# A change to a kernel

A Trainium2 kernel in Tile. Each change is traced through the code before it is run; then its result is given, and at the end why.

## The inputs

From the reference program:

~~~python
D_MODEL = 1024
BATCH = 1
SEQ = 1024
DEPTH = 1
N_META = 16
D_MIX = D_MODEL
D_ATTN = D_MIX // 2
D_CONV = D_MIX - D_ATTN
ATTN_HEADS = 4
HEAD_DIM = D_ATTN // (2 * ATTN_HEADS)
V_HEAD_DIM = 2 * HEAD_DIM
ROPE_DIM = HEAD_DIM // 4
ROPE_THETA = 500000.0
CONV_WIDTH = 31
D_FF = 4 * D_MODEL
Q_BLOCK = 128
EPS = 1e-6
N_Q_COLS = ATTN_HEADS * 2 * HEAD_DIM
N_K_COLS = ATTN_HEADS * 2 * HEAD_DIM
N_V_COLS = ATTN_HEADS * V_HEAD_DIM
N_C_COLS = 2 * D_CONV
D_IN = N_Q_COLS + N_K_COLS + N_V_COLS + N_C_COLS
kernel_name = "hymba_diffattn_conformer_hybrid"
_drawn_inputs = setup_inputs
def setup_inputs(seed: int = 0) -> dict:
    key = jax.random.key(seed)
    ks = jax.random.split(key, 20)
    f = jnp.float32
    n = lambda k, shape, s: (jax.random.normal(k, shape, f) * s).astype(f)
    return {
        "x": n(ks[0], (BATCH, SEQ, D_MODEL), 1.0),
        "meta_tokens": n(ks[1], (N_META, D_MODEL), 1.0),
        "norm1_gain": 1.0 + n(ks[2], (DEPTH, D_MODEL), 0.02),
        "w_in": n(ks[3], (DEPTH, D_MODEL, D_IN), D_MODEL ** -0.5),
        "q_norm_gain": 1.0 + n(ks[4], (DEPTH, HEAD_DIM), 0.02),
        "k_norm_gain": 1.0 + n(ks[5], (DEPTH, HEAD_DIM), 0.02),
        "lambda_q1": n(ks[6], (DEPTH, HEAD_DIM), 0.1),
        "lambda_k1": n(ks[7], (DEPTH, HEAD_DIM), 0.1),
        "lambda_q2": n(ks[8], (DEPTH, HEAD_DIM), 0.1),
        "lambda_k2": n(ks[9], (DEPTH, HEAD_DIM), 0.1),
        "subln_gain": 1.0 + n(ks[10], (DEPTH, V_HEAD_DIM), 0.02),
        "conv_w": n(ks[11], (DEPTH, CONV_WIDTH, D_CONV), CONV_WIDTH ** -0.5),
        "conv_b": n(ks[12], (DEPTH, D_CONV), 0.02),
        "conv_ln_gain": 1.0 + n(ks[13], (DEPTH, D_CONV), 0.02),
        "conv_ln_bias": n(ks[14], (DEPTH, D_CONV), 0.02),
        "w_out": n(ks[15], (DEPTH, D_MIX, D_MODEL), D_MIX ** -0.5),
        "norm2_gain": 1.0 + n(ks[16], (DEPTH, D_MODEL), 0.02),
        "w_up": n(ks[17], (DEPTH, D_MODEL, D_FF), D_MODEL ** -0.5),
        "w_down": n(ks[18], (DEPTH, D_FF, D_MODEL), D_FF ** -0.5),
    }
def setup_inputs(seed=0):
    import zlib
    import numpy as np
    out = dict(_drawn_inputs(seed))
    spreads = {}
    factors = {'norm1_gain': 2.851,
     'q_norm_gain': 6.126,
     'k_norm_gain': 5.251,
     'lambda_q1': 4.294,
     'lambda_k2': 8.0,
     'subln_gain': 5.054,
     'conv_b': 4.123,
     'conv_ln_gain': 6.486,
     'conv_ln_bias': 7.658,
     'norm2_gain': 3.51}
    for name, (base, spread) in spreads.items():
        noise = np.random.default_rng([zlib.crc32(name.encode()), seed]).standard_normal(out[name].shape)
        drawn = base * np.exp(spread * noise) if base else spread * noise
        out[name] = __import__('jax').numpy.asarray(drawn.astype(out[name].dtype))
    for name, factor in factors.items():
        out[name] = (out[name] * factor).astype(out[name].dtype)
    return out
~~~

## The kernel

This version passes the check below. Parts that the changes do not touch are left out, as marked.

~~~python
import math
from contextlib import ExitStack
import concourse.bass as bass
import concourse.tile as tile
from concourse import mybir
from concourse.masks import make_identity
from concourse._compat import with_exitstack
F32 = mybir.dt.float32
F32R = mybir.dt.float32r
BF16 = mybir.dt.bfloat16
AF = mybir.ActivationFunctionType
ALU = mybir.AluOpType
AX = mybir.AxisListType
P = 128
D = 1024
NT = 8
NMETA = 16
# ... lines 18 to 24 stand in the diff
NSLOT = 7
MASKED = -1e30
# ... lines 27 to 33 stand in the diff
    tc: tile.TileContext,
    x: bass.AP,
    meta: bass.AP,
    w_in: bass.AP,
    q_gain: bass.AP,
    k_gain: bass.AP,
    lams: bass.AP,
    cols: bass.AP,
    taps: bass.AP,
    rope: bass.AP,
    ngains: bass.AP,
    w_out: bass.AP,
    w_up: bass.AP,
    w_down: bass.AP,
    out: bass.AP,
):
    nc = tc.nc
    V, S, T, G = nc.vector, nc.scalar, nc.tensor, nc.gpsimd
    cp = ctx.enter_context(tc.tile_pool(name="cp", bufs=1))
# ... lines 53 to 61 stand in the diff
        return sp.tile(shape, dt, tag="tmp", name=name, bufs=4)
# ... lines 63 to 69 stand in the diff
    ident = cp.tile([P, P], F32, tag="ident", name="ident")
    make_identity(nc, ident)
    identb = cp.tile([P, P], BF16, tag="identb", name="identb")
    V.tensor_copy(identb, ident)
    maskb = cp.tile([P, P], BF16, tag="maskb", name="maskb")
    G.memset(maskb, 0.0)
    G.affine_select(out=maskb, in_=maskb, compare_op=ALU.is_ge, fill=MASKED, base=0,
# ... lines 77 to 104 stand in the diff
    cv_pool = tc.tile_pool(name="cv_pool", bufs=1, side="right", reuse_waits="tile")
    cvp = cv_pool.__enter__()
    xm = cp.tile([P, 2, 8, NMETA], F32R, tag="xm", name="xm")
    mraw = slot([NMETA, D], F32, "mraw")
    nc.sync.dma_start(mraw, meta)
    xs = [slot([P, 4, D], F32, f"xs{g}") for g in range(2)]
    for t in range(2):
        nc.sync.dma_start(xs[0][:, t, :], x[t * P:(t + 1) * P, :])
    gains = cp.tile([P, 2, 8], F32, tag="gains", name="gains")
    nc.sync.dma_start(gains, ngains)
    xT = []
    for c in range(4):
        xT.append(slot([P, 2, 8, 260], F32R, f"xT{c}"))
    def xcol(t):
        return 4 + P * (t % 2)
    def norm_tile(src, parts, dst):
        ss = small([P, 1], "ss")
# ... lines 122 to 129 stand in the diff
                k = hf * 4 + q
                T.transpose(bank[:, q, :parts], src[:, k * P:(k + 1) * P], ident[:parts, :parts])
            dst(hf, bank)
    def meta_dst(hf, bank):
        split(xm[:, 0, 4 * hf:4 * hf + 4, :], xm[:, 1, 4 * hf:4 * hf + 4, :], bank[:, :, :NMETA])
    norm_tile(mraw, NMETA, meta_dst)
# ... lines 136 to 139 left out
    def x_tile(t):
        def tok_dst(hf, bank):
            c0 = xcol(t)
            split(xT[t // 2][:, 0, 4 * hf:4 * hf + 4, c0:c0 + P],
                  xT[t // 2][:, 1, 4 * hf:4 * hf + 4, c0:c0 + P], bank)
        norm_tile(xs[t // 4][:, t % 4, :], P, tok_dst)
    x_tile(0)
    x_tile(1)
    wu = [load_in(3)]
    for t in range(2, 8):
        nc.sync.dma_start(xs[t // 4][:, t % 4, :], x[t * P:(t + 1) * P, :])
    for t in range(2, 8):
# ... lines 152 to 182 stand in the diff
    V.tensor_tensor(out=lpr, in0=lraw[:, 0:2, :], in1=lraw[:, 2:4, :], op=ALU.mult)
    lsum = cp.tile([P, 2], F32, tag="lsum", name="lsum")
    V.tensor_reduce(lsum, lpr, axis=AX.X, op=ALU.add)
    lexp = cp.tile([P, 2], F32, tag="lexp", name="lexp")
    S.activation(lexp, lsum, AF.Exp)
# ... lines 188 to 214 stand in the diff
            pu = []
            for ag in range(2):
                ps = pa.tile([P, 512], F32, tag="mm", name="pu")[:, :260]
                f0 = 256 * jj + P * ag
                for k in range(8):
                    wk = w[k // 4]
                    three(ps, (wk[:, 0, k % 4, f0:f0 + P], wk[:, 1, k % 4, f0:f0 + P]),
                          (xT[c][:, 0, k, :], xT[c][:, 1, k, :]), k == 0, k == 7)
# ... lines 223 to 236 stand in the diff
            else:
                c0 = xcol(t)
                st = (xT[t // 2][:, 0, k, c0:c0 + P], xT[t // 2][:, 1, k, c0:c0 + P])
            wk = w[k // 4]
            three(ps, st, (wk[:, 0, k % 4, :], wk[:, 1, k % 4, :]), k == 0, k == 7)
        return ps
    def sumsq(ps, n):
        ss = small([P, 8], "ss8")
        for g in range(8):
            junk = sp.tile([P, HD], BF16, tag="junk", name="junk3", bufs=2)
            S.activation(junk[:n], ps[:, g * HD:(g + 1) * HD], AF.Square, accum_out=ss[:n, g:g + 1])
        return ss
    def rope_inplace(v, tab, tt, n):
        m1 = tmp([P, 2, 8, 16], F32, "rot")
        for ab in range(2):
            V.tensor_tensor(out=m1[:n, ab], in0=v[:, :, 0:16],
# ... lines 253 to 275 stand in the diff
            ktf = kt.bitcast(F32).rearrange("p h b d -> p (h b d)")
# ... lines 277 to 347 stand in the diff
        qt_lo = qt[:, 256:384].rearrange("p (c d) -> p c d", c=2)
        S.activation(qt_dup, qsrc.unsqueeze(2).broadcast_to([P, 2, 2, HD]), AF.Copy)
        V.tensor_tensor(out=qt_lo, in0=qsrc, in1=qt_dup[:, :, 0, :].bitcast(F32), op=ALU.subtract)
        qtf = qt.bitcast(F32)
# ... lines 352 to 447 stand in the diff
        for h in range(NH):
            T.transpose(bank[:, h, :], osb[:, h, :], ident)
        mt = ma[i // 4]
        cs = slice((i % 4) * P, (i % 4) * P + P)
# ... lines 452 to 459 stand in the diff
        else:
            ps = pool.tile([P, 512], F32, tag="mm", name="po")
        cs = slice((t % 4) * P, (t % 4) * P + P)
        src = m[t // 4]
        for e in range(4):
            three(ps, (src[:, 0, e, cs], src[:, 1, e, cs]), (w[:, 0, e, :], w[:, 1, e, :]), e == 0, e == 3)
        return ps
# ... lines 467 to 521 stand in the diff
        cs = slice((t % 4) * P, (t % 4) * P + P)
        if t % 4 == 3:
            hn[t // 4] = [slot([P, 2, 4, 512], F32R, f"hn{t // 4}{kf}") for kf in range(2)]
        ss = small([P, 1], "ss")
# ... lines 526 to 543 stand in the diff
    def load_up(b):
        return [load_half(w_up[512 * hf:512 * hf + 512, 512 * b:512 * b + 512], f"wup{hf}",
                          gains[:, 1, 4 * hf:4 * hf + 4]) for hf in range(2)]
    def load_down(b):
        return [load_half(w_down[512 * b:512 * b + 512, 512 * nh:512 * nh + 512], f"wdn{nh}",
                          pool=aux if nh else None) for nh in range(2)]
    wup = load_up(0)
    wdn = load_down(0)
# ... lines 552 to 558 stand in the diff
                for k in range(8):
                    w = wup[k // 4]
                    mv = hn[c][k // 4]
                    three(ps, (w[:, 0, k % 4, f * P:(f + 1) * P], w[:, 1, k % 4, f * P:(f + 1) * P]),
                          (mv[:, 0, k % 4, :], mv[:, 1, k % 4, :]), k == 0, k == 7)
                r = tmp([P, 512], F32, "r")
                S.activation(r, ps, AF.Relu)
                V.tensor_tensor(out=r, in0=r, in1=r, op=ALU.mult)
                split(dst[:, 0, f, :], dst[:, 1, f, :], r)
# ... lines 568 to 570 left out
        for t in reversed(range(NT)):
            hv = h2[t // 4][:, t % 4, :]
            src = at[t // 4]
            cs = slice((t % 4) * P, (t % 4) * P + P)
            for nh in range(2):
                ps = pcm.tile([P, 512], F32, tag="mm", name="pd")
                for f in range(4):
                    three(ps, (src[:, 0, f, cs], src[:, 1, f, cs]), (wdn[nh][:, 0, f, :], wdn[nh][:, 1, f, :]),
                          f == 0, f == 3)
                hs = hv[:, 512 * nh:512 * nh + 512]
                V.tensor_tensor(out=hs, in0=hs, in1=ps, op=ALU.add)
                if b == NB - 1:
                    nc.sync.dma_start(out[t * P:(t + 1) * P, 512 * nh:512 * nh + 512], hs)
        wdn = nwdn
def kernel(**inputs):
# ... lines 586 to 589 left out
    w_in = f["w_in"][0]
# ... lines 591 to 597 left out
    wu = w_in[:, 1536:].reshape(D, 2, 4, P).transpose(0, 2, 1, 3).reshape(D, 1024)
    w_all = np.concatenate([w_in[:, :1536], wu], axis=1)
    ngains = np.stack([f["norm1_gain"][0].reshape(8, P).T, f["norm2_gain"][0].reshape(8, P).T], axis=1)
    cols = np.zeros((P, 4, 4), np.float32)
    for n, name in enumerate(("conv_b", "conv_ln_gain", "conv_ln_bias")):
        cols[:, :, n] = f[name][0].reshape(4, P).T
    cols[:, 0, 3] = f["subln_gain"][0]
    taps = f["conv_w"][0].reshape(TAPS, 4, P).transpose(2, 1, 0)
    arrs = [
        ("x", f["x"][0]),
        ("meta", f["meta_tokens"]),
        ("w_in", w_all),
# ... lines 610 to 616 left out
        ("w_out", f["w_out"][0]),
        ("w_up", f["w_up"][0]),
        ("w_down", f["w_down"][0]),
    ]
    nc = bacc.Bacc("TRN2", target_bir_lowering=False, num_devices=1, dynamic_dma_scratch_size=512)
    arrays, args = {}, []
    for name, a in arrs:
        a = np.ascontiguousarray(a)
# ... lines 625 to 631 stand in the diff
~~~

## The check

Each version is built for the chip and then run in the instruction-level simulator with its race detector on. The run must end, and the outputs must be finite and agree with the reference within bounds. A version can fail by a data race, a semaphore race, a deadlock, NaN or inf, wrong values, a read of memory that it has not written, or a refusal by the build. The simulator fills memory that was never written with NaN and refuses most reads of bytes that still belong to an earlier tile. Tile gives a tile its slot at its first write; tiles of one tag take their slots in the order in which the code first writes them, while other ready work may be reordered; a deadlock over slots is found when the kernel is built.

## Change 1, to the kernel above

~~~diff
--- before.py
+++ after.py
@@ -18,7 +18,6 @@
 NPOS = NMETA + NT * P
 NH = 4
 HD = 64
-LAG = 14
 TAPS = 31
 NF = 4096
 EPS = 1e-6
@@ -27,7 +26,23 @@
 LATER = -200000
 LOOK = 2
 UQB = 3
-FIN = 2
+FIN = 3
+VPOS = 3
+SPOS = 6
+APOS = 1
+CACT = [-4] * 4 + [-1, -1, 0, 0]
+VBANK = "xsxsxxxxx"
+C0 = 2
+CS = 1.0
+W0 = 17
+AOUT = (21, 21, 22, 23, 24, 25, 26, 27, 28, 29, 31, 32)
+KLAG = 1
+KACT = False
+YD = 3
+LNS = (0, 1, 2, 3)
+CSP = 3
+BLAG = 1
+PRI = -150
 @with_exitstack
 def hybrid_layer_kernel(
     ctx: ExitStack,
@@ -53,9 +68,9 @@
     sp = ctx.enter_context(tc.tile_pool(name="sp", bufs=3))
     big = ctx.enter_context(tc.tile_pool(name="big", bufs=NSLOT))
     dr = ctx.enter_context(tc.tile_pool(name="dr", bufs=1, space=bass.MemoryType.DRAM))
+    trp = ctx.enter_context(tc.tile_pool(name="trp", bufs=2, space=bass.MemoryType.PSUM))
     ps_a = tc.tile_pool(name="ps_a", bufs=6, space=bass.MemoryType.PSUM, reuse_waits="tile")
     pa = ps_a.__enter__()
-    tr = [pa, "tr", 2]
     def slot(shape, dt, name):
         return big.tile(shape, dt, tag="slot", name=name)
     def tmp(shape, dt, name):
@@ -63,7 +78,8 @@
     def small(shape, name, bufs=2):
         return sp.tile(shape, F32, tag=name, name=name, bufs=bufs)
     def tr_bank(name):
-        return tr[0].tile([P, 4, P], F32, tag=tr[1], name=name, bufs=tr[2])
+        return trp.tile([P, 4, P], F32, tag="tr", name=name)
+    RS = G
     warm = cp.tile([P, 1], F32, tag="warm", name="warm")
     G.memset(warm, 0.0)
     S.activation(warm, warm, AF.Exp)
@@ -77,28 +93,31 @@
                     pattern=[[-1, P]], channel_multiplier=1)
     mhalf = cp.tile([P, 8], F32, tag="mhalf", name="mhalf")
     G.memset(mhalf, -0.5)
-    def rsqrt_of(dst, ss, scale, n, parts=P):
-        ms = small([P, 8], "ms", 4)
-        G.tensor_scalar(ms[:parts, :n], ss, scale, EPS, ALU.mult, ALU.add)
-        G.tensor_tensor(out=dst, in0=ms[:parts, :n], in1=mhalf[:parts, :n], op=ALU.pow)
+    def rsqrt_of(dst, ss, eps):
+        parts, n = ss.shape
+        ms = small([P, 8], "ms", 4)[:parts, :n]
+        RS.tensor_scalar(ms, ss, eps, None, ALU.add)
+        G.tensor_tensor(out=dst, in0=ms, in1=mhalf[:parts, :n], op=ALU.pow)
     def split(hi, lo, src):
         S.activation(hi, src, AF.Copy)
         V.tensor_tensor(out=lo, in0=src, in1=hi.bitcast(F32), op=ALU.subtract)
+    def load_row(w, src, k, gain=None):
+        raw = sp.tile([P, 512], F32, tag="raw", name="raw", bufs=4)
+        nc.sync.dma_start(raw, src[k * P:(k + 1) * P, :])
+        if gain is None:
+            split(w[:, 0, k, :], w[:, 1, k, :], raw)
+        else:
+            g = gain[:, k:k + 1]
+            S.activation(w[:, 0, k, :], raw, AF.Identity, scale=g)
+            V.scalar_tensor_tensor(w[:, 1, k, :], raw, g, w[:, 0, k, :].bitcast(F32), ALU.mult, ALU.subtract)
     def load_half(src, name, gain=None, pool=None):
         w = (pool or wpool[0]).tile([P, 2, 4, 512], F32R, tag="slot", name=name)
         for k in range(4):
-            raw = sp.tile([P, 512], F32, tag="raw", name="raw", bufs=4)
-            nc.sync.dma_start(raw, src[k * P:(k + 1) * P, :])
-            if gain is None:
-                split(w[:, 0, k, :], w[:, 1, k, :], raw)
-            else:
-                g = gain[:, k:k + 1]
-                S.activation(w[:, 0, k, :], raw, AF.Identity, scale=g)
-                V.scalar_tensor_tensor(w[:, 1, k, :], raw, g, w[:, 0, k, :].bitcast(F32), ALU.mult, ALU.subtract)
+            load_row(w, src, k, gain)
         return w
-    def load_in(g):
-        return [load_half(w_in[512 * hf:512 * hf + 512, 512 * g:512 * g + 512], f"w{g}{hf}", gains[:, 0, 4 * hf:4 * hf + 4])
-                for hf in range(2)]
+    def load_in(g, pools=(None, None)):
+        return [load_half(w_in[512 * hf:512 * hf + 512, 512 * g:512 * g + 512], f"w{g}{hf}",
+                          gains[:, 0, 4 * hf:4 * hf + 4], pools[hf]) for hf in range(2)]
     wpool = [None]
     wp_a = tc.tile_pool(name="wp_a", bufs=3, reuse_waits="tile")
     wpool[0] = wp_a.__enter__()
@@ -122,8 +141,8 @@
         junk = sp.tile([P, D], BF16, tag="tmp", name="junk", bufs=4)
         S.activation(junk[:parts, :], src, AF.Square, accum_out=ss[:parts])
         rs = small([P, 1], "rs")
-        rsqrt_of(rs[:parts], ss[:parts], 1.0 / D, 1, parts)
-        V.tensor_scalar(src, src, rs[:parts, 0:1], None, ALU.mult)
+        rsqrt_of(rs[:parts], ss[:parts], D * EPS)
+        V.tensor_scalar(src, src, rs[:parts, 0:1], D ** 0.5, ALU.mult, ALU.mult)
         for hf in range(2):
             bank = tr_bank("xtr")
             for q in range(4):
@@ -152,31 +171,35 @@
         x_tile(t)
     cvec = cp.tile([P, 4, 4], F32, tag="cvec", name="cvec")
     nc.sync.dma_start(cvec, cols)
-    cw = cp.tile([P, 4, TAPS], F32, tag="cw", name="cw")
+    cw = cvp.tile([P, 4, TAPS], F32, tag="cw", name="cw")
     nc.sync.dma_start(cw, taps)
     V.tensor_scalar(cw, cw, 0.5, None, ALU.mult)
     lnh = cp.tile([P, 2, 4], F32, tag="lnh", name="lnh")
     V.tensor_scalar(lnh[:, 0, :], cvec[:, :, 1], 0.5, None, ALU.mult)
     V.tensor_scalar(lnh[:, 1, :], cvec[:, :, 2], 0.5, None, ALU.mult)
     gsub = cp.tile([P, 1], F32, tag="gsub", name="gsub")
-    V.tensor_scalar(gsub, cvec[:, 0, 3:4], 1.0 - 0.2, None, ALU.mult)
+    V.tensor_scalar(gsub, cvec[:, 0, 3:4], (1.0 - 0.2) * P ** 0.5, None, ALU.mult)
     gq = tmp([P, HD], F32, "gq")
     gk = tmp([P, HD], F32, "gk")
     nc.sync.dma_start(gq, q_gain.partition_broadcast(P))
     nc.sync.dma_start(gk, k_gain.partition_broadcast(P))
     rtab = tmp([P, 9, 2, 8], F32, "rtab")
     nc.sync.dma_start(rtab, rope)
-    qtab = cp.tile([P, 9, 2, 16], F32, tag="qtab", name="qtab")
-    ktab = cp.tile([P, 9, 2, 16], F32, tag="ktab", name="ktab")
+    tab_pool = tc.tile_pool(name="tab_pool", bufs=1, side="right", reuse_waits="tile")
+    tbp = tab_pool.__enter__()
+    qtab = tbp.tile([P, 9, 2, 16], F32, tag="qtab", name="qtab")
+    ktab = tbp.tile([P, 9, 2, 16], F32, tag="ktab", name="ktab")
     for tab, g in ((qtab, gq), (ktab, gk)):
         for half in range(2):
             gh = g[:, 8 * half:8 * half + 8].unsqueeze(1).broadcast_to([P, 9, 8])
             V.tensor_tensor(out=tab[:, :, 0, 8 * half:8 * half + 8], in0=rtab[:, :, 0, :], in1=gh, op=ALU.mult)
             V.tensor_tensor(out=tab[:, :, 1, 8 * half:8 * half + 8], in0=rtab[:, :, 1, :], in1=gh, op=ALU.mult)
         V.tensor_scalar(tab[:, :, 1, 8:16], tab[:, :, 1, 8:16], -1.0, None, ALU.mult)
+    V.tensor_scalar(qtab, qtab, HD ** 0.5, None, ALU.mult)
     gqk = cp.tile([P, HD], F32, tag="gqk", name="gqk")
     V.memset(gqk, 1.0)
     V.tensor_tensor(out=gqk[:, 16:], in0=gq[:, 16:], in1=gk[:, 16:], op=ALU.mult)
+    V.tensor_scalar(gqk[:, 16:], gqk[:, 16:], HD ** 0.5, None, ALU.mult)
     lraw = tmp([P, 4, HD], F32, "lraw")
     nc.sync.dma_start(lraw, lams.partition_broadcast(P))
     lpr = tmp([P, 2, HD], F32, "lpr")
@@ -188,27 +211,56 @@
     nlam = cp.tile([P, 1], F32, tag="nlam", name="nlam")
     V.tensor_tensor(out=nlam, in0=lexp[:, 1:2], in1=lexp[:, 0:1], op=ALU.subtract)
     V.tensor_scalar(nlam, nlam, -(0.8 - 0.6 * math.exp(-0.3 * 0)), None, ALU.add)
-    acc = []
-    def cvt(n, name):
-        return cvp.tile([P, NPOS], F32, tag="cv", name=name, bufs=6)[:, :n]
-    def conv(j, hb):
-        a = cvt(D, f"acc{j}")
-        acc.append(a)
+    NK = NPOS // 2
+    KO = NMETA // 2
+    csum = cvp.tile([P, 4, 15], F32, tag="csum", name="csum")
+    V.tensor_tensor(out=csum, in0=cw[:, :, 30:1:-2], in1=cw[:, :, 29::-2], op=ALU.add)
+    cb2 = cvp.tile([P, 4], F32, tag="cb2", name="cb2")
+    V.tensor_scalar(cb2, cvec[:, :, 0], 2.0, None, ALU.mult)
+    yt = cvp.tile([P, 4, NPOS], F32, tag="yt", name="yt")
+    def fir(dst, src, k0, tap, n, bias, ka, kb):
+        if bias is None:
+            S.activation(dst[:, ka - k0:kb - k0], src[:, ka:kb], AF.Copy, scale=tap(0))
+        else:
+            S.activation(dst[:, ka - k0:kb - k0], src[:, ka:kb], AF.Identity, bias=bias, scale=tap(0))
+        for d in range(1, n):
+            lo = max(ka, d)
+            o = dst[:, lo - k0:kb - k0]
+            V.scalar_tensor_tensor(o, src[:, lo - d:kb - d], tap(d), o, ALU.mult, ALU.add)
+    cab = {}
+    def conv_taps(j, ka, kb, which):
+        hb = yt[:, j, :].rearrange("p (s k) -> p s k", s=2)
+        def even(d):
+            return cw[:, j, TAPS - 1 - 2 * d:TAPS - 2 * d]
+        def odd(d):
+            return cw[:, j, TAPS - 2 - 2 * d:TAPS - 1 - 2 * d]
+        def both(d):
+            return csum[:, j, d:d + 1] if d < 15 else even(d)
         with tc.high_priority(offset=LATER):
-            S.activation(a, hb[:, TAPS - 1 - LAG:], AF.Identity, bias=cvec[:, j, 0:1], scale=cw[:, j, TAPS - 1:TAPS])
-            for w in range(TAPS - 2, -1, -1):
-                lo = max(0, LAG - w)
-                o = a[:, lo:]
-                V.scalar_tensor_tensor(o, hb[:, lo + w - LAG:w - LAG + D], cw[:, j, w:w + 1], o, ALU.mult, ALU.add)
+            if ka == 0:
+                cab[j] = [cvp.tile([P, NK - KO + o], F32, tag=n, name=n) for n, o in (("ca", 0), ("cb", 1), ("cc", 0))]
+            ca, cb, cc = cab[j]
+            if "a" in which:
+                fir(ca, hb[:, 0, :], KO, even, 16, cvec[:, j, 0:1], max(ka, KO), kb)
+            if "b" in which:
+                fir(cb, hb[:, 1, :], KO - 1, odd, 15, None, max(ka, KO - 1), kb)
+            if "c" in which:
+                xs_ = cvp.tile([P, NK], F32, tag="cx", name="cx")
+                V.tensor_tensor(out=xs_, in0=hb[:, 0, :], in1=hb[:, 1, :], op=ALU.add)
+                fir(cc, xs_, KO, both, 16, cb2[:, j:j + 1], KO, NK)
+                y = yt[:, j, 0:D].rearrange("p (k s) -> p k s", s=2)
+                V.tensor_tensor(out=y[:, :, 0], in0=ca, in1=cb[:, 0:NK - KO], op=ALU.add)
+                V.tensor_tensor(out=cc, in0=cc, in1=ca, op=ALU.subtract)
+                V.tensor_tensor(out=y[:, :, 1], in0=cc, in1=cb[:, 1:], op=ALU.subtract)
     def three(ps, st, mv, first, last):
         T.matmul(ps, st[0], mv[0], start=first, stop=False)
         T.matmul(ps, st[0], mv[1], start=False, stop=False)
         T.matmul(ps, st[1], mv[0], start=False, stop=last)
     for jp in range(2):
-        if jp == 1:
-            wu.append(load_in(4))
+        if jp == 0:
+            wu.append(load_in(4, (None, big)))
+            wk_ = load_in(1, (big, None))
         w = wu[jp]
-        hb = [cvt(NPOS, f"hb{2 * jp + jj}") for jj in range(2)]
         order = [(0, 0), (0, 1)] if jp == 0 else []
         order += [(c, jj) for jj in range(2) for c in range(4) if (c, jj) not in order]
         for c, jj in order:
@@ -223,14 +275,16 @@
                 pu.append(ps)
             th = tmp([P, 260], F32, "th")
             S.activation(th, pu[1], AF.Tanh, scale=0.5)
-            for n0, n1, c0 in ((4, 260, NMETA + 256 * c), (0, 4, 4 * c)):
-                V.scalar_tensor_tensor(hb[jj][:, c0:c0 + n1 - n0], th[:, n0:n1], 1.0, pu[0][:, n0:n1],
-                                       ALU.add, ALU.mult)
+            for n0, n1, k0 in ((4, 260, KO + P * c), (0, 4, 2 * c)):
+                dst = yt[:, 2 * jp + jj, :].rearrange("p (s k) -> p k s", s=2)[:, k0:k0 + (n1 - n0) // 2, :]
+                V.scalar_tensor_tensor(dst, th[:, n0:n1].rearrange("p (k s) -> p k s", s=2), 1.0,
+                                       pu[0][:, n0:n1].rearrange("p (k s) -> p k s", s=2), ALU.add, ALU.mult)
+            j = 2 * jp + jj
             if c == 3:
-                conv(2 * jp + jj, hb[jj])
-    def proj(w, t):
+                conv_taps(j, 0, NK, "abc")
+    def proj(w, t, bank=None):
         n = NMETA if t is None else P
-        ps = pa.tile([P, 512], F32, tag="mm", name="pq")[:n, :]
+        ps = (pa.tile([P, 512], F32, tag="mm", name="pq") if bank is None else bank)[:n, :]
         for k in range(8):
             if t is None:
                 st = (xm[:, 0, k, :], xm[:, 1, k, :])
@@ -253,23 +307,31 @@
                             in1=tab[:n, tt, ab, :].unsqueeze(1).broadcast_to([n, 8, 16]), op=ALU.mult)
         V.tensor_tensor(out=v[:, :, 0:8], in0=m1[:n, 0, :, 0:8], in1=m1[:n, 1, :, 8:16], op=ALU.add)
         V.tensor_tensor(out=v[:, :, 8:16], in0=m1[:n, 0, :, 8:16], in1=m1[:n, 1, :, 0:8], op=ALU.add)
-    wk_ = load_in(1)
     kst = [slot([P, 4, NPOS], F32R, f"kst{hp}") for hp in range(2)]
-    for tt in range(9):
-        t = None if tt == 0 else tt - 1
+    kpend = []
+    kn_pool = tc.tile_pool(name="kn_pool", bufs=2, side="right", reuse_waits="tile")
+    knp = kn_pool.__enter__()
+    def k_front(tt):
         n = NMETA if tt == 0 else P
-        c0 = 0 if tt == 0 else NMETA + P * t
-        ps = proj(wk_, t)
+        ps = proj(wk_, None if tt == 0 else tt - 1)
         ss = sumsq(ps, n)
         rk = small([P, 8], "rk")
-        rsqrt_of(rk[:n], ss[:n], 1.0 / HD, 8, n)
-        kn = cvp.tile([P, 512], F32, tag="kn", name="kn", bufs=2)[:n]
+        rsqrt_of(rk[:n], ss[:n], HD * EPS)
+        kn = knp.tile([P, 512], F32, tag="kn", name="kn", bufs=KLAG + 1)[:n]
         kv = kn.rearrange("p (g d) -> p g d", d=HD)
-        V.tensor_tensor(out=kv, in0=ps.rearrange("p (g d) -> p g d", d=HD),
-                        in1=rk[:n].unsqueeze(2).broadcast_to([n, 8, HD]), op=ALU.mult)
+        if KACT:
+            for g in range(8):
+                S.activation(kv[:, g, :], ps[:, g * HD:(g + 1) * HD], AF.Identity, scale=rk[:n, g:g + 1])
+        else:
+            V.tensor_tensor(out=kv, in0=ps.rearrange("p (g d) -> p g d", d=HD),
+                            in1=rk[:n].unsqueeze(2).broadcast_to([n, 8, HD]), op=ALU.mult)
         rope_inplace(kv, ktab, tt, n)
+        return tt, kn
+    def k_back(tt, kn):
+        n = NMETA if tt == 0 else P
+        c0 = 0 if tt == 0 else NMETA + P * (tt - 1)
         for hp in range(2):
-            kt = cvp.tile([P, 2, 4, HD], F32R, tag="kt", name="kt", bufs=2)[:n]
+            kt = knp.tile([P, 2, 4, HD], F32R, tag="kt", name="kt", bufs=2)[:n]
             src = kn.rearrange("p (a h c d) -> p a h c d", a=2, h=2, c=2)[:, hp]
             split(kt[:, :, 0::3, :], kt[:, :, 1:3, :], src)
             bank = tr_bank("ktr")
@@ -277,71 +339,75 @@
             for q in range(4):
                 T.transpose(bank[:, q, :n], ktf[:, q * P:(q + 1) * P], ident[:n, :n])
             S.activation(kst[hp][:, :, c0:c0 + n], bank[:, :, :n], AF.Copy)
+    for tt in range(9 + KLAG):
+        if tt < 9:
+            kpend.append(k_front(tt))
+        if tt >= KLAG:
+            k_back(*kpend.pop(0))
+    kn_pool.__exit__(None, None, None)
     wq_ = load_in(0)
     qs = slot([P, NT, 512], F32, "qs")
     r8 = cp.tile([P, NT, 8], F32, tag="r8", name="r8")
     for t in range(NT):
         ps = proj(wq_, t)
         ss = sumsq(ps, P)
-        rsqrt_of(r8[:, t, :], ss, 1.0 / HD, 8)
-        G.tensor_scalar(r8[:, t, :], r8[:, t, :], HD ** -0.5, None, ALU.mult)
+        rsqrt_of(r8[:, t, :], ss, HD * EPS)
         qv = qs[:, t, :].rearrange("p (g d) -> p g d", d=HD)
         V.tensor_tensor(out=qv, in0=ps.rearrange("p (g d) -> p g d", d=HD),
                         in1=gqk.unsqueeze(1).broadcast_to([P, 8, HD]), op=ALU.mult)
         V.tensor_tensor(out=qv[:, :, 0:1], in0=qv[:, :, 0:1], in1=qv[:, :, 0:1], op=ALU.max)
         rope_inplace(qv, qtab, t + 1, P)
     wv_ = load_in(2)
-    vs = []
-    for t in range(NT):
-        ps = proj(wv_, t)
-        if t % 4 == 0:
-            vs.append(slot([P, 4, NH, 2, P], F32R, f"vs{t // 4}"))
-        dst = vs[t // 4][:, t % 4]
-        split(dst[:, :, 0, :], dst[:, :, 1, :], ps.rearrange("p (h e) -> p h e", h=NH))
-    ps = proj(wv_, None)
-    wp_a.__exit__(None, None, None)
-    at_pool = tc.tile_pool(name="at_pool", bufs=2, reuse_waits="tile")
-    ap = at_pool.__enter__()
-    vm = ap.tile([NMETA, NH, 2, P], F32R, tag="vm", name="vm", bufs=1)
-    split(vm[:, :, 0, :], vm[:, :, 1, :], ps.rearrange("p (h e) -> p h e", h=NH))
+    vs, mc = [], []
     ps_a.__exit__(None, None, None)
+    tab_pool.__exit__(None, None, None)
     ps_b = tc.tile_pool(name="ps_b", bufs=2, space=bass.MemoryType.PSUM, reuse_waits="tile")
     pb = ps_b.__enter__()
-    tr[:] = [pb, "tr", 2]
-    cn = slot([P, NT, 512], F32, "cn")
-    for t in range(NT):
-        bank = tr_bank("ctr")
+    st_pool = tc.tile_pool(name="st_pool", bufs=1, side="right", reuse_waits="tile")
+    stp = st_pool.__enter__()
+    def xbank(name):
+        return pb.tile([P, 4, P], F32, tag="x", name=name, bufs=2).rearrange("p a b -> p (a b)")
+    def vbank(t):
+        if VBANK[t] == "x":
+            return xbank("pv")
+        return pb.tile([P, 1024], F32, tag="s", name="pv")[:, :512]
+    state = {}
+    def conv_norm(t):
+        cs = slice(t * P, (t + 1) * P)
+        if t in LNS:
+            bank = pb.tile([P, 8, P], F32, tag="s", name="ctrs")[:, 0:4, :]
+        else:
+            bank = tr_bank("ctr")
         for j in range(4):
-            T.transpose(bank[:, j, :], acc[j][:, t * P:(t + 1) * P], ident)
-        ct = cn[:, t, :]
-        S.activation(ct, bank.rearrange("p a b -> p (a b)"), AF.Copy)
+            T.transpose(bank[:, j, :], yt[:, j, cs], ident)
+        flat = bank.rearrange("p a b -> p (a b)")
         st6 = small([P, 6], "st6")
-        V.bn_stats(st6, ct)
+        V.bn_stats(st6, flat)
         mv = small([P, 2], "mv")
         V.bn_aggr(mv, st6)
         rs = small([P, 1], "rs")
-        rsqrt_of(rs, mv[:, 1:2], 1.0, 1)
-        V.tensor_scalar(ct, ct, mv[:, 0:1], rs[:, 0:1], ALU.subtract, ALU.mult)
-    cv_pool.__exit__(None, None, None)
-    aux = ctx.enter_context(tc.tile_pool(name="aux", bufs=2, side="right", reuse_waits="tile"))
-    mc = []
-    for hf in range(2):
-        mc.append((aux if hf else big).tile([P, 2, 4, 512], F32R, tag="slot", name=f"mc{hf}"))
-        for j in range(4):
-            bank = tr_bank("ctr2")
-            for q in range(4):
-                T.transpose(bank[:, q, :], cn[:, 4 * hf + q, j * P:(j + 1) * P], ident)
-            flat = bank.rearrange("p a b -> p (a b)")
-            y = tmp([P, 512], F32, "y")
+        rsqrt_of(rs, mv[:, 1:2], EPS)
+        V.tensor_scalar(yt[:, :, cs], bank, mv[:, 0:1], rs[:, 0:1], ALU.subtract, ALU.mult)
+    def conv_act(hf, j):
+        if j == 0:
+            mc.append(slot([P, 2, 4, 512], F32R, f"mc{hf}"))
+        bank = tr_bank("ctr2")
+        for q in range(4):
+            t = 4 * hf + q
+            T.transpose(bank[:, q, :], yt[:, j, t * P:(t + 1) * P], ident)
+        flat = bank.rearrange("p a b -> p (a b)")
+        y = tmp([P, 512], F32, "y")
+        if j < YD:
+            V.tensor_scalar(y, flat, lnh[:, 0, j:j + 1], lnh[:, 1, j:j + 1], ALU.mult, ALU.add)
+        else:
             S.activation(y, flat, AF.Identity, bias=lnh[:, 1, j:j + 1], scale=lnh[:, 0, j:j + 1])
-            th = tmp([P, 512], F32, "th2")
-            S.activation(th, y, AF.Tanh)
-            V.scalar_tensor_tensor(y, th, 1.0, y, ALU.add, ALU.mult)
-            split(mc[hf][:, 0, j, :], mc[hf][:, 1, j, :], y)
+        th = tmp([P, 512], F32, "th2")
+        S.activation(th, y, AF.Tanh)
+        V.scalar_tensor_tensor(y, th, 1.0, y, ALU.add, ALU.mult)
+        split(mc[hf][:, 0, j, :], mc[hf][:, 1, j, :], y)
     ma = [None, None]
     l0s = small([P, NT, NH], "l0s", bufs=1)
-    state = {}
-    def qstack(i, h):
+    def qstack(i, h, pool=None):
         qt = sp.tile([P, 384], F32R, tag="raw", name="qt", bufs=4)
         qsrc = qs[:, i, h * P:(h + 1) * P].rearrange("p (c d) -> p c d", c=2)
         qt_dup = qt[:, 0:256].rearrange("p (c b d) -> p c b d", c=2, b=2)
@@ -352,96 +418,100 @@
         bank = pb.tile([P, 4, P], F32, tag="x", name="qtr", bufs=2)
         for q in range(3):
             T.transpose(bank[:, q, :], qtf[:, q * P:(q + 1) * P], ident)
-        uq = ap.tile([P, 3, P], F32R, tag="uq", name="uq", bufs=UQB)
+        uq = pool.tile([P, 3, P], F32R, tag="uq0", name="uq0") if pool else ap.tile([P, 3, P], F32R, tag="uq", name="uq", bufs=UQB)
         S.activation(uq, bank[:, 0:3, :], AF.Copy)
-        return uq
-    def scores(i, h, uq):
+        return uq, bank
+    def scores(i, h, uq, bank, pool=None):
         nkeys = NMETA + P * (i + 1)
-        pt = ap.tile([P, 2, NPOS], F32, tag="pt", name="pt", bufs=3)
+        pt = (pool.tile([P, 2, NPOS], F32, tag="pt0", name="pt0") if pool
+              else ap.tile([P, 2, NPOS], F32, tag="pt", name="pt", bufs=3))
         l1 = small([P, 1], "l1", 4)
+        lead = NMETA if nkeys > 1024 else 0
+        nmain = nkeys - lead
+        def score(ps, c, k0, k1):
+            kt = kst[h // 2][:, 2 * (h % 2) + c, :]
+            rows = slice(64 * c, 64 * c + 64)
+            diag = k1 == nkeys
+            T.matmul(ps, uq[:, c, :], kt[:, k0:k1], start=True, stop=False)
+            T.matmul(ps, uq[rows, 2, :], kt[rows, k0:k1], start=False, stop=not diag)
+            if diag:
+                T.matmul(ps[:, k1 - k0 - P:k1 - k0], identb, maskb, start=False, stop=True)
         for c in range(2):
             g = 2 * h + c
-            kt = kst[h // 2][:, 2 * (h % 2) + c, :]
-            rows = slice(64 * c, 64 * c + 64)
             lsum_ = l0s[:, i, h:h + 1] if c == 0 else l1
-            def score(ps, k0, k1):
-                diag = k1 == nkeys
-                T.matmul(ps, uq[:, c, :], kt[:, k0:k1], start=True, stop=False)
-                T.matmul(ps, uq[rows, 2, :], kt[rows, k0:k1], start=False, stop=not diag)
-                if diag:
-                    T.matmul(ps[:, k1 - k0 - P:k1 - k0], identb, maskb, start=False, stop=True)
+            if lead:
+                msp = bank[:, 3, lead * c:lead * c + lead]
+                score(msp, c, 0, lead)
+                msb = small([P, NMETA], "msb", 4)
+                V.tensor_copy(msb, msp)
+                mxm = small([P, 1], "mxm", 4)
+                V.tensor_reduce(mxm, msb, axis=AX.X, op=ALU.max)
             sps = pb.tile([P, 1024], F32, tag="s", name="sps")
-            lead = 0
-            mx = small([P, 2], "mx", 4)
-            bias = small([P, 1], "bias", 4)
-            if nkeys > 1024:
-                lead = NMETA
-                msp = tr_bank("msp")[:, 0, :NMETA]
-                score(msp, 0, NMETA)
-                V.tensor_reduce(mx[:, 1:2], msp, axis=AX.X, op=ALU.max)
-            nmain = nkeys - lead
             if nmain <= 512:
                 base = 0
-                score(sps[:, 0:nmain], lead, nkeys)
+                score(sps[:, 0:nmain], c, lead, nkeys)
             else:
                 hfw = nmain // 2
                 base = 512 - hfw
-                score(sps[:, base:512], lead, lead + hfw)
-                score(sps[:, 512:512 + hfw], lead + hfw, nkeys)
+                score(sps[:, base:512], c, lead, lead + hfw)
+                score(sps[:, 512:512 + hfw], c, lead + hfw, nkeys)
             smain = sps[:, base:base + nmain]
-            V.tensor_reduce(mx[:, 0:1], smain, axis=AX.X, op=ALU.max)
+            mx = small([P, 1], "mx", 4)
+            bias = small([P, 1], "bias", 4)
+            V.tensor_reduce(mx, smain, axis=AX.X, op=ALU.max)
             if lead:
-                V.tensor_tensor(out=mx[:, 0:1], in0=mx[:, 0:1], in1=mx[:, 1:2], op=ALU.max)
-            V.scalar_tensor_tensor(bias, mx[:, 0:1], -1.0, r8[:, i, g:g + 1], ALU.mult, ALU.mult)
+                V.tensor_tensor(out=mx, in0=mx, in1=mxm, op=ALU.max)
+            V.scalar_tensor_tensor(bias, mx, -1.0, r8[:, i, g:g + 1], ALU.mult, ALU.mult)
             S.activation(pt[:, c, lead:nkeys], smain, AF.Exp, bias=bias[:, 0:1], scale=r8[:, i, g:g + 1],
                          accum_out=lsum_)
             if lead:
                 le = small([P, 1], "le")
-                S.activation(pt[:, c, 0:lead], msp, AF.Exp, bias=bias[:, 0:1], scale=r8[:, i, g:g + 1],
+                S.activation(pt[:, c, 0:lead], msb, AF.Exp, bias=bias[:, 0:1], scale=r8[:, i, g:g + 1],
                              accum_out=le)
                 V.tensor_tensor(out=lsum_, in0=lsum_, in1=le, op=ALU.add)
         return pt, l1
     def mix(i, h, pt, l1):
         nkeys = NMETA + P * (i + 1)
-        if h == 0:
-            state["osb"] = tmp([P, NH, P], F32, "osb")
-            state["oss"] = small([P, NH], "oss")
-            if i in (7, 3):
-                ma[i // 4] = slot([P, 2, NH, 512], F32R, f"ma{i // 4}")
-        osb, oss = state["osb"], state["oss"]
         rc = small([P, 1], "rc")
         V.reciprocal(rc, l1)
         V.scalar_tensor_tensor(rc, l0s[:, i, h:h + 1], nlam[:, 0:1], rc, ALU.mult, ALU.mult)
         a = pt[:, 0, 0:nkeys]
         V.scalar_tensor_tensor(a, pt[:, 1, 0:nkeys], rc[:, 0:1], a, ALU.mult, ALU.add)
         u = ap.tile([P, 2, 9, P], F32R, tag="u", name="u")
-        hi, lo = u[:, 0], u[:, 1]
-        blocks = [(0, NMETA)] + [(NMETA + P * b, P) for b in range(i + 1)]
-        ops = pb.tile([P, 4, P], F32, tag="x", name="ops", bufs=2).rearrange("p a b -> p (a b)")[:, :256]
         groups = [[0]] + [list(range(b, min(b + 4, i + 2))) for b in range(1, i + 2, 4)]
         for grp in groups:
-            n = blocks[grp[0]][1]
             bank = tr_bank("atr")
+            n = NMETA if grp[0] == 0 else P
             for q, b in enumerate(grp):
-                k0, w = blocks[b]
-                T.transpose(bank[:w, q, :], a[:, k0:k0 + w], ident)
+                k0 = NMETA + P * (b - 1) if b else 0
+                T.transpose(bank[:n, q, :], a[:, k0:k0 + n], ident)
             b0, b1 = grp[0], grp[-1] + 1
-            split(hi[:n, b0:b1, :], lo[:n, b0:b1, :], bank[:n, :b1 - b0, :])
-            for b in grp:
-                vb = (vm if b == 0 else vs[(b - 1) // 4][:, (b - 1) % 4])[:, h]
-                T.matmul(ops, hi[:n, b, :], vb.rearrange("p a e -> p (a e)"), start=b == 0, stop=False)
-                T.matmul(ops[:, 0:P], lo[:n, b, :], vb[:, 0, :], start=False, stop=b == i + 1)
+            split(u[:n, 0, b0:b1, :], u[:n, 1, b0:b1, :], bank[:n, :b1 - b0, :])
+        return u
+    def values(i, h, u):
+        if h == 0:
+            state["osb"] = tmp([P, NH, P], F32, "osb")
+            state["oss"] = small([P, NH], "oss")
+        osb, oss = state["osb"], state["oss"]
+        ops = pb.tile([P, 4, P], F32, tag="x", name="ops", bufs=2).rearrange("p a b -> p (a b)")[:, :256]
+        for b in range(i + 2):
+            n = P if b else NMETA
+            vb = (vs[(b - 1) // 4][:, (b - 1) % 4] if b else vm)[:, h]
+            T.matmul(ops, u[:n, 0, b, :], vb.rearrange("p a e -> p (a e)"), start=b == 0, stop=False)
+            T.matmul(ops[:, 0:P], u[:n, 1, b, :], vb[:, 0, :], start=False, stop=b == i + 1)
         ob = ap.tile([P, P], F32, tag="ob", name="ob")
         S.activation(ob, ops[:, P:2 * P], AF.Copy)
         V.tensor_tensor(out=osb[:, h, :], in0=ops[:, 0:P], in1=ob, op=ALU.add)
         S.activation(ob, osb[:, h, :], AF.Square, accum_out=oss[:, h:h + 1])
     def finish(i, osb, oss):
+        if i % 4 == 3:
+            ma[i // 4] = (aux if i == 7 else big).tile([P, 2, NH, 512], F32R, tag="slot", name=f"ma{i // 4}")
         r0 = small([P, NH], "r0")
         V.reciprocal(r0, l0s[:, i, :])
         V.tensor_tensor(out=oss, in0=oss, in1=r0, op=ALU.mult)
         V.tensor_tensor(out=oss, in0=oss, in1=r0, op=ALU.mult)
         sr = small([P, NH], "sr")
-        rsqrt_of(sr, oss, 1.0 / P, NH)
+        rsqrt_of(sr, oss, P * EPS)
         V.tensor_tensor(out=sr, in0=sr, in1=r0, op=ALU.mult)
         V.tensor_tensor(out=osb, in0=osb, in1=sr.unsqueeze(2).broadcast_to([P, NH, P]), op=ALU.mult)
         bank = tr_bank("otr")
@@ -452,8 +522,12 @@
         S.activation(mt[:, 0, :, cs], bank, AF.Identity, scale=gsub[:, 0:1])
         V.scalar_tensor_tensor(mt[:, 1, :, cs], bank, gsub[:, 0:1], mt[:, 0, :, cs].bitcast(F32),
                                ALU.mult, ALU.subtract)
-    def wout(e, nh):
-        return load_half(w_out[512 * e:512 * e + 512, 512 * nh:512 * nh + 512], f"wo{e}{nh}", pool=aux)
+    def wout(e, nh, rows):
+        if 0 in rows:
+            pool = aux if e == 1 or nh == 0 else big
+            state[e, nh] = pool.tile([P, 2, 4, 512], F32R, tag="slot", name=f"wo{e}{nh}")
+        for k in rows:
+            load_row(state[e, nh], w_out[512 * e:512 * e + 512, 512 * nh:512 * nh + 512], k)
     def half_out(pool, m, w, t):
         if pool is pb:
             ps = pb.tile([P, 4, P], F32, tag="x", name="po", bufs=2).rearrange("p a b -> p (a b)")
@@ -467,55 +541,85 @@
     cvo = {}
     def conv_out(t, nh):
         if t == NT - 1:
-            state["woc"] = wout(1, nh)
-        ps = half_out(pb, mc, state["woc"], t)
+            wout(1, nh, range(4))
+        ps = half_out(pb, mc, state[1, nh], t)
+        xr = sp.tile([P, 512], F32, tag="raw", name="xr", bufs=4)
+        nc.sync.dma_start(xr, x[t * P:(t + 1) * P, 512 * nh:512 * nh + 512])
         st = tmp([P, 512], F32, "cvo")
-        S.activation(st, ps, AF.Copy)
+        V.tensor_tensor(out=st, in0=xr, in1=ps, op=ALU.add)
         cvo[t, nh] = dr.tile([P, 512], F32, tag=f"cvo{t}{nh}", name=f"cvo{t}{nh}")
         nc.sync.dma_start(cvo[t, nh], st)
     h2 = [None, None]
-    def attn_out(pool, t):
-        if t % 4 == 3:
-            h2[t // 4] = slot([P, 4, D], F32, f"h2{t // 4}")
-        for nh in range(2):
-            hs = h2[t // 4][:, t % 4, 512 * nh:512 * nh + 512]
-            nc.sync.dma_start(hs, x[t * P:(t + 1) * P, 512 * nh:512 * nh + 512])
-            cr = sp.tile([P, 512], F32, tag="raw", name="cr", bufs=4)
-            nc.sync.dma_start(cr, cvo[t, nh])
-            ps = half_out(pool, ma, state["woa"][nh], t)
-            V.tensor_tensor(out=hs, in0=hs, in1=cr, op=ALU.add)
-            V.tensor_tensor(out=hs, in0=hs, in1=ps, op=ALU.add)
+    def attn_out(pool, t, nh):
+        if t % 4 == 3 and nh == 0:
+            h2[t // 4] = (big if t == 7 else aux).tile([P, 4, D], F32, tag="slot", name=f"h2{t // 4}")
+        hs = h2[t // 4][:, t % 4, 512 * nh:512 * nh + 512]
+        nc.sync.dma_start(hs, cvo[t, nh])
+        ps = half_out(pool, ma, state[0, nh], t)
+        V.tensor_tensor(out=hs, in0=hs, in1=ps, op=ALU.add)
+    uqs, pend = [], []
+    for t in range(NT):
+        ps = proj(wv_, t, vbank(t))
+        if t % 4 == 0:
+            vs.append(slot([P, 4, NH, 2, P], F32R, f"vs{t // 4}"))
+        dst = vs[t // 4][:, t % 4]
+        pv = ps.rearrange("p (h e) -> p h e", h=NH)
+        split(dst[:, :, 0, :], dst[:, :, 1, :], pv)
+        if t == VPOS:
+            for tt in range(NT):
+                conv_norm(tt)
+        if t == SPOS:
+            uqs.append(qstack(7, 0, stp))
+            pend.append(scores(7, 0, *uqs.pop(0), stp))
+        for k in range(8):
+            if CACT[k] == t - 10:
+                conv_act(k // 4, k % 4)
+    psm = proj(wv_, None, vbank(NT))
+    wp_a.__exit__(None, None, None)
+    at_pool = tc.tile_pool(name="at_pool", bufs=2, reuse_waits="tile")
+    ap = at_pool.__enter__()
+    vm = ap.tile([NMETA, NH, 2, P], F32R, tag="vm", name="vm", bufs=1)
+    split(vm[:, :, 0, :], vm[:, :, 1, :], psm.rearrange("p (h e) -> p h e", h=NH))
     units = [(i, h) for i in reversed(range(NT)) for h in range(NH)]
-    fill = [(conv_out, t, nh) for nh in range(2) for t in reversed(range(NT))]
-    fill_at = {n: fill[n - 2:n - 1] for n in range(2, 18)}
-    uqs, pend, done = [], [], []
-    for n in range(-LOOK, len(units)):
-        m = n + LOOK + 1
-        for m in ([m] if n > -LOOK else [0, m]):
+    fill_at = {}
+    for k, (t, nh) in enumerate([(t, nh) for nh in range(2) for t in reversed(range(NT))]):
+        fill_at.setdefault(C0 + int(k * CS), []).append((conv_out, t, nh))
+    for k in range(8):
+        fill_at.setdefault(W0 + k // 2, []).append((wout, 0, k // 4, [k % 4]))
+    for k, n in enumerate(AOUT):
+        fill_at.setdefault(n, []).append((attn_out, pb, 7 - k // 2, k % 2))
+    mixed, done, aux = [], [], None
+    for n in range(-LOOK, len(units) + BLAG):
+        for m in ([n + LOOK + 1] if n > -LOOK else [1]):
             if m < len(units):
                 uqs.append(qstack(*units[m]))
-        if n + LOOK < len(units):
-            pend.append(scores(*units[n + LOOK], uqs.pop(0)))
+        if 0 < n + LOOK < len(units):
+            pend.append(scores(*units[n + LOOK], *uqs.pop(0)))
+        for k in range(8):
+            if CACT[k] == n:
+                conv_act(k // 4, k % 4)
+        if n == APOS:
+            st_pool.__exit__(None, None, None)
+            cv_pool.__exit__(None, None, None)
+            aux = ctx.enter_context(tc.tile_pool(name="aux", bufs=2, side="right", reuse_waits="tile"))
         if n < 0:
             continue
-        i, h = units[n]
-        mix(i, h, *pend.pop(0))
-        if h == NH - 1:
-            done.append((n + FIN, i, state["osb"], state["oss"]))
-        if done and (n >= done[0][0] or n == len(units) - 1):
-            finish(*done.pop(0)[1:])
-        with tc.high_priority(offset=-150):
+        if n < len(units):
+            mixed.append(mix(*units[n], *pend.pop(0)))
+        if n >= BLAG:
+            i, h = units[n - BLAG]
+            values(i, h, mixed.pop(0))
+            if h == NH - 1:
+                done.append((n + FIN, i, state["osb"], state["oss"]))
+            if done and (n >= done[0][0] or n - BLAG == len(units) - 1):
+                finish(*done.pop(0)[1:])
+        with tc.high_priority(offset=PRI):
             for f, *a in fill_at.get(n, []):
                 f(*a)
-            if n == 18:
-                state["woa"] = [wout(0, nh) for nh in range(2)]
-            if n in (19, 22, 25, 28):
-                attn_out(pb, 7 - (n - 19) // 3)
     at_pool.__exit__(None, None, None)
     ps_b.__exit__(None, None, None)
     wpool[0] = ctx.enter_context(tc.tile_pool(name="wp_b", bufs=3, reuse_waits="tile"))
     pcm = ctx.enter_context(tc.tile_pool(name="ps_c", bufs=6, space=bass.MemoryType.PSUM, reuse_waits="tile"))
-    tr[:] = [pcm, "tr", 2]
     hn = [None, None]
     def norm2(t):
         hv = h2[t // 4][:, t % 4, :]
@@ -526,18 +630,23 @@
         junk = sp.tile([P, D], BF16, tag="tmp", name="junk2", bufs=4)
         S.activation(junk, hv, AF.Square, accum_out=ss)
         rs = small([P, 1], "rs")
-        rsqrt_of(rs, ss, 1.0 / D, 1)
+        rsqrt_of(rs, ss, D * EPS)
         for kf in range(2):
             xn = tmp([P, 512], F32, "xn")
-            V.tensor_scalar(xn, hv[:, 512 * kf:512 * kf + 512], rs[:, 0:1], None, ALU.mult)
+            V.tensor_scalar(xn, hv[:, 512 * kf:512 * kf + 512], rs[:, 0:1], D ** 0.5, ALU.mult, ALU.mult)
             bank = tr_bank("htr")
             for q in range(4):
                 T.transpose(bank[:, q, :], xn[:, q * P:(q + 1) * P], ident)
             dst = hn[t // 4][kf]
             split(dst[:, 0, :, cs], dst[:, 1, :, cs], bank)
-    for t in (3, 2, 1, 0):
-        attn_out(pcm, t)
-        norm2(t + 4)
+    late = [(7 - k // 2, k % 2) for k in range(len(AOUT), 16)]
+    for t in (7, 6, 5, 4):
+        norm2(t)
+        for _ in range(2):
+            if late and t < 7:
+                attn_out(pcm, *late.pop(0))
+    for a in late:
+        attn_out(pcm, *a)
     for t in (3, 2, 1, 0):
         norm2(t)
     NB = NF // 512
@@ -552,7 +661,7 @@
     for b in range(NB):
         at = [None, None]
         for c in (1, 0):
-            dst = (big if c else aux).tile([P, 2, 4, 512], F32R, tag="slot", name=f"at{c}")
+            dst = big.tile([P, 2, 4, 512], F32R, tag="slot", name=f"at{c}")
             at[c] = dst
             for f in range(4):
                 ps = pcm.tile([P, 512], F32, tag="mm", name="pf")
@@ -625,7 +734,7 @@
         arrays[f"in_{name}"] = a
         args.append(nc.dram_tensor(f"in_{name}", a.shape, mybir.dt.from_np(a.dtype), kind="ExternalInput").ap())
     args.append(nc.dram_tensor("out_0", (NT * P, D), F32, kind="ExternalOutput").ap())
-    with tile.TileContext(nc) as tc:
+    with tile.TileContext(nc, schedule_with_timeline_sim=True) as tc:
         hybrid_layer_kernel(tc, *args)
     r = run_bass_kernel_spmd(nc, [arrays], core_ids=[0])
     return r.results[0]["out_0"].reshape(1, NT * P, D)
~~~

### Trace

1. Hunks in order.
 - Constants: `LAG` goes, `FIN` becomes 3, schedule constants arrive.
 - `trp` holds two PSUM banks; `tr_bank` always uses it.
 - `rsqrt_of` takes an eps, and its scale moves into later multiplies.
 - `load_row` is split out; `load_in` takes pools.
 - `cw`, `qtab` and `ktab` move to right-side pools.
 - The convolution becomes a two-phase filter on `yt`.
 - K is split front/back in `kn_pool`; V, conv norm and unit 0's scores interleave in `pb`.
 - `msp` moves into the `qtr` bank; `mix` and `values` separate by `BLAG`.
 - `x` is added in `conv_out`; slots of `mc`, `ma`, `wo`, `h2`, `at` change pool. The timeline flag is set on the context.

2. PSUM. First phase: `trp` 2 + `ps_a` 6 = 8 banks. Then `ps_b`: tag `x` 2, tag `s` two tiles of 4096 bytes = 4, plus 2 = 8. Then `ps_c` 6 + 2. This equals the eight banks the Trainium skill gives.

3. Scales. `(ss + D*EPS)^-0.5 * D**0.5` equals the old norm. For K the factor 8 is missing from `rk`; it returns on the query side by `V.tensor_scalar(qtab, qtab, HD ** 0.5...)` for columns 0-15 (where `gqk` stays 1) and `gqk[:, 16:]` for the rest. `r8` was 8/8 times the new value, so dropping the `HD ** -0.5` line is exact. `gsub` gains `P ** 0.5` for `sr`. `bias` and `Exp` both use `r8`, consistent.

4. Convolution. Old: output at position p sums cw[30-m]·h[p-m]. With e, o the even and odd positions, y[2k] = Σ cw[30-2d] e[k-d] + Σ cw[29-2d] o[k-1-d]. `ca` starts at k=8 with 512 columns; `cb` starts at 7 with 513, so `cb[:, 0:512]` is k-1 and `cb[:, 1:]` is k. `cc` uses (A+B)(e+o) with bias 2b; minus `ca`, minus `cb`, it leaves A·o + B·e + b. `csum` index d is cw[30-2d]+cw[29-2d], d 0..14; d=15 takes `even(15)`. First trip d=1: lo=8, src 7..519. Last d=15: lo=15, src 0..505, dst 7..512. Values right; every column of each buffer is first written by the ACT line (`ka - k0` = 0).

5. Writes to `yt`: c=0 writes k 8..136 and meta k 0..2; c=3 writes 392..520 and 6..8. All 520 are covered before `if c == 3:` for each j, since (0,jj) comes earlier. `y` overwrites columns 0..1023 only after `ca`, `cb` and `xs_` have read `hb`; Tile orders the write-after-read. `conv_norm` rewrites `yt[:, :, cs]` after its four transposes, and `conv_act` transposes block j,t back: channel by token, as before.

6. Operand forms. `cw[:, :, 29::-2]` steps backwards; whether the slicing accepts it is not shown, though it names 15 legal elements. `AF.Copy` with a `[P,1]` scale is a pointer scale, which ACTIVATE takes. `conv_norm` and `conv_act` read one PSUM tensor; the GLU reads SBUF `th` and one PSUM `pu`. GpSimd reads only SBUF in `rsqrt_of`. These hold, with a small doubt on the slice.

7. `msp` in `bank[:, 3, ...]`. Does `start=True` damage uq? The matmul needs `uq`, so the copy out of `bank[:, 0:3]` is done. For c=1 it clears bits for the bank, not data, and c=0 was already closed by `stop=not diag` (k1=16, nkeys=1040) and copied to `msb`. Same-bank read and write within one tile are serialised by Tile. Columns 0..15 and 16..31 are disjoint.

8. Tag `x`, two slots. The bank outlives `qstack` only for units 0..3. n=-2: qtr1. n=-1: qtr2, then scores(1) frees qtr1. n=0: qtr3, scores(2). n=1: qtr4, scores(3) frees qtr3, then `ops` of unit 0. Each wait is met by earlier code. In V, pv0 may wait for `vs0`, which needs xT0 free after proj(1); proj(1) uses tag `s`, so it proceeds. No cycle.

9. Tag `slot` in `big`, seven slots. mraw, xs0, xs1, xT0-3 fill it; w41 and w10 take two freed, kst0 the third, kst1 w41's after jp=1, qs w10's. vs0 gets xT0's, vs1 xT1's, mc0 (t=6) xT2's after proj(5), mc1 (n=-1) xT3's. Live: kst 2, qs, vs 2, mc 2 = 7. mc frees after n=17, vs1 after values at n=16. Then wo01 (n=19), h21 (n=21), ma0 (n=23) take three. Later hn1 takes two of kst/qs/vs0, hn0 two more; ma0 and wo01 free after the `late` items, so at1 and at0 fit beside h21 and hn: 7. No deadlock.

10. `wp_a`: w30, w31, w40; w11 waits for w30, freed when jp=0 ends. The four raw buffers it holds are not needed by jp=0. Right.

11. `aux`, two slots: wo10 (n=2), ma1 (n=7), wo11 (n=10, after conv_out(0,0) at n=9), wo00 (n=17, appended after conv_out(0,1)), h20 (n=28, after attn_out(4,1) at n=27 frees ma1), wdn1 after wo00. Next wdn1 waits for the down pass, which needs no `aux` slot. The prefetch lines are left out, but nothing printed in the down pass takes raw.

12. Order. finish(4) at n=19 precedes attn_out at 21; finish(3) 23 before 28; finish(2) 27 before 31; i=1 at 31, i=0 at 32 (last n). `late` holds t=1,0, run in norm2's loop. osb lives six iterations, the next starts four later: two of four `tmp`. `u`: two live, two bufs. `pt`: units n..n+2, three bufs. CACT -4 occurs only in the V loop (t=6), the others only in the n loop.

13. Right-side stack: cv, tab, kn out, tab out, st, then st and cv out, aux. Last in, first out. `pt0` is last read in mix(0) at n=0, `yt` at n=0, exit at n=1.

14. Space at the peak, after `at_pool` opens beside cv and st. cp 2912; sp 18368; big 7×16640 = 116480; at_pool 4608+24960+18432+1024+4096 = 53120; cvp 512+256+32+16640+2048+2080+2048+2080 = 25696; st 1536+8320 = 9856. Sum 226432. The active partition is 229376, and `dynamic_dma_scratch_size=512` replaces the usual carveout; about 2.4 KB remain if it counts per partition. It fits, narrowly.

15. No fault follows. The riskiest access is `msp` inside the shared `qtr` bank, closed by `V.tensor_copy(msb, msp)` and the dependence on `uq`. Remaining doubts are the narrow space total and the negative slice. A pass is forecast.

Verdict before the run: it passes the check (chance of passing: 82 in 100).

### Result

The version passed the check.

## Why change 1 passed

A near version read memory that it had not written, or went out of bounds:

~~~text
RuntimeError: Attempt to read data for sbuf tensor yt_401 (id: 83) accessed memory that's partially uninitialized
~~~

From that version to this one (the hunks that bear on the fault; 7 others are left out):

~~~diff
--- before.py
+++ after.py
@@ -40,5 +40,6 @@
 KACT = False
 YD = 3
-CSP = 1
+LNS = (0, 1, 2, 3)
+CSP = 3
 BLAG = 1
 PRI = -150
@@ -279,9 +281,5 @@
                                        pu[0][:, n0:n1].rearrange("p (k s) -> p k s", s=2), ALU.add, ALU.mult)
             j = 2 * jp + jj
-            if j == 0 and c == CSP:
-                conv_taps(0, 0, KO + P * (CSP + 1), "ab")
-            if j == 0 and c == 3 and CSP < 3:
-                conv_taps(0, KO + P * (CSP + 1), NK, "abc")
-            elif c == 3 and j > 0:
+            if c == 3:
                 conv_taps(j, 0, NK, "abc")
     def proj(w, t, bank=None):
~~~

The easiest place to break is the filter's start time. Each 260-column GLU tile writes its main block and also four meta positions, through `(0, 4, 2 * c)`. In `yt[:, j, :]`, viewed as k 0 to 519, chunk c=0 fills k 0-1 and 8-135. Chunk c=3 fills k 6-7 and 392-519. The history just before k=8 therefore arrives last. `if c == 3:` keeps `conv_taps(j, 0, NK, "abc")` behind all four chunks, in both `jp` passes.

The near version, with `CSP = 1`, called `conv_taps(0, 0, KO + P * (CSP + 1), "ab")` after c=1, when k 0-3 and 8-263 were written and k 4-7 were not. "a" at d=1 reads `src[:, 7:263]`, and "b" starts directly at k=7. The message names `yt_401` as partially uninitialized. It does not name the instruction, so these reads are the likely ones.

The deciding rule is the check's, shown by the message: no read of bytes not yet written. The column map comes from the code. Tile orders a read after writes already traced, and a write issued later in the code cannot protect it. The kernel before this change also convolved only at `c == 3`.

On a chip. No chip run of this version is shown, and a pass in the simulator leaves that open.

The trace in hindsight. The forecast was right. Step 5 decided it: "c=0 writes k 8..136 and meta k 0..2; c=3 writes 392..520 and 6..8", with the `c == 3` guard. Step 15 called `msp` the riskiest access, but the near run broke on the `yt` columns that step 5 had closed.

The recounts agree: 226432 bytes in step 14, eight banks in step 2, and the slots and iterations of steps 8 to 12.

The pass settles, for build and simulator, step 6's doubt about `cw[:, :, 29::-2]` and step 14's narrow fit. It does not confirm how `dynamic_dma_scratch_size` is counted, which was a guess. Step 11 rested partly on the left-out prefetch lines.

To carry over. When a filter is started before all chunks of its input are written, map each chunk to the columns it fills and check the earliest taps' history; here the meta columns just before the first output were filled by the last chunk.
